# A change to a kernel

A Trainium2 kernel in raw Bass. Each change is traced through the code before it is run; then its result is given, and at the end why.

## The inputs

From the reference program:

~~~python
D_MODEL = 1024
BATCH = 1
SEQ = 256
DEPTH = 2
GRID_W = 64
D_GROUP = 256
N_GROUPS = 4
D_MIX = N_GROUPS * D_GROUP
HEAD_DIM = 64
CONV_A_WIDTH = 31
CONV_B_WIDTH = 3
SWA_Q_HEADS = D_GROUP // HEAD_DIM
SWA_KV_HEADS = 2
SWA_WINDOW = 128
SWA_BLOCK = 128
NA_HEADS = D_GROUP // HEAD_DIM
NA_KH_MAX = 8
NA_KW = 16
ROPE_THETA = 10000.0
EPS = 1e-6
NEG_INF = -1e30
SPLIT_SIZES = (
    D_GROUP, D_GROUP, D_GROUP,
    D_GROUP, D_GROUP, D_GROUP, D_GROUP,
    SWA_Q_HEADS * HEAD_DIM, SWA_KV_HEADS * HEAD_DIM,
    SWA_KV_HEADS * HEAD_DIM, D_GROUP,
    NA_HEADS * HEAD_DIM, NA_HEADS * HEAD_DIM,
    NA_HEADS * HEAD_DIM, D_GROUP,
)
D_IN = sum(SPLIT_SIZES)
D_MIX_2 = D_MODEL
FOX_WIDTH = D_MIX_2 // 4
DIL_WIDTH = D_MIX_2 // 4
HGRN_WIDTH = D_MIX_2 // 2
FOX_HEADS = FOX_WIDTH // HEAD_DIM
DIL_HEADS = DIL_WIDTH // HEAD_DIM
HGRN_EXPAND = 128
HGRN_HEADS = HGRN_WIDTH // HGRN_EXPAND
HGRN_VDIM = HGRN_WIDTH // HGRN_HEADS
HGRN_FDIM = HGRN_HEADS * HGRN_EXPAND
def setup_inputs(seed=0):
    out = dict(first_inputs(seed))
    for name, value in second_inputs(seed + 1).items():
        if name != "x":
            out[name + "_2"] = value
    return out
def setup_inputs(seed=0):
    import zlib
    import numpy as np
    out = dict(_drawn_inputs(seed))
    spreads = {}
    factors = {'conv_a_b': 4.641,
     'ln_a_g': 3.039,
     'ln_a_b': 8.0,
     'swa_sink': 8.0,
     'na_rpb': 5.955,
     'ffn1_norm_2': 4.644,
     'mix_norm_2': 4.104,
     'hgrn_lower_bounds_2': 31.968,
     'hgrn_out_norm_2': 22.678,
     'ffn2_norm_2': 5.581,
     'final_norm_2': 8.283}
    for name, (base, spread) in spreads.items():
        noise = np.random.default_rng([zlib.crc32(name.encode()), seed]).standard_normal(out[name].shape)
        drawn = base * np.exp(spread * noise) if base else spread * noise
        out[name] = jnp.asarray(drawn.astype(out[name].dtype))
    for name, factor in factors.items():
        out[name] = (out[name] * factor).astype(out[name].dtype)
    return out
~~~

## The kernel

This version passes the check below. Parts that the changes do not touch are left out, as marked.

~~~python
from contextlib import ExitStack
import numpy as np
import concourse.bass as bass
from concourse import mybir
F32 = mybir.dt.float32
F32R = mybir.dt.float32r
I32 = mybir.dt.int32
U8 = mybir.dt.uint8
ACT = mybir.ActivationFunctionType
ALU = mybir.AluOpType
X = mybir.AxisListType.X
P = 128
D = 1024
S = 256
KT = D // P
NT = S // P
DEPTH = 2
G = 256
HD = 64
NH = 4
TAPS_A = 31
TAPS_B = 3
PAD_A = TAPS_A // 2
GRID_W = 64
GRID_ROWS = S // GRID_W
RPB_ROWS = 15
RPB_COLS = 31
NA_KW = 16
F = 2816
FT = F // P
RING = 3
EPS = 1e-6
NEG = -1e30
SCALE = HD ** -0.5
LB_FLOOR = 1e-30
LN_SPLIT = 2.0 ** -60
# ... lines 37 to 40 left out
FF_COL = 3 * G
# ... lines 42 to 46 left out
NPROJ = 14
NWOUT = 4
LAYER_1 = NPROJ + NWOUT
FFN = FT + FT // 2
LAYER_2 = 2 * FFN + NPROJ + NWOUT
BASE_2 = DEPTH * LAYER_1
SLOTS = BASE_2 + DEPTH * LAYER_2
FFN_TURNS = (FT // 2 - 1) // 2
TAPS_OF = [4, 4, 2, 2, 2, 2, 3, 3, 3, 3, 3]
assert sum(TAPS_OF) == TAPS_A
BIAS_TAP = 22
GATES_1 = 5
GATES_2 = 4
SC_1, SC_2 = 7, 7
LV_2 = 5
HORDER = [0, 2, 1, 3]
AUX_1, AUX_2 = 9, 29
PROJ_2 = 2 * FT + NPROJ
A_CW, A_CB, A_LG, A_LB, A_BW, A_ROWS = 0, 62, 64, 66, 68, 74
B_HN, B_LB, B_ROWS = 0, 4, 8
B_A, B_L1M, B_C1, B_KS, B_ALL = 8, 12, 16, 20, 24
C_ID, C_ROT1, C_SWAP, C_ROT2, C_COS, C_SIN, C_SWA, C_FOX, C_DIL, C_NA, C_FREQ, NCONST = (
    0, 128, 256, 384, 512, 768, 1024, 1536, 2048, 2560, 2624, 2626)
LEVELS = 7
# ... lines 71 to 100 left out
    col = np.arange(P) % GRID_W
# ... lines 102 to 112 left out
def stacks_kernel(nc, a, out):
    with ExitStack() as ctx:
        def sb(name, shape, dt=F32):
            return ctx.enter_context(nc.sbuf_tensor(name, shape, dt))
        def psum(name, shape):
            return ctx.enter_context(nc.psum_tensor(name, shape, F32))
        def sem(name):
            return ctx.enter_context(nc.semaphore(name))
# ... lines 121 to 128 left out
        proj = sb("proj", [P, NPROJ, 2 * S])
# ... lines 130 to 149 left out
        parB = sb("parB", [P, B_ALL])
# ... lines 151 to 171 left out
        WA = S + 2 * PAD_A
# ... lines 173 to 176 left out
        WB = S + 2
        cb_in = wk[:, o2:o2 + 2 * WB].rearrange("p (c w) -> p c w", c=2)
        tmp_act = [wk[:, q * 2 * S:(q + 1) * 2 * S] for q in range(2)]
        fwd, rev, xq, ex = work[:, 0, :], work[:, 1, :], work[:, 2, :], work[:, 3, :]
# ... lines 181 to 187 left out
        FIRST_CONSTS = 16 * 4
        CONSTS = 16 * (4 + DEPTH)
# ... lines 190 to 193 left out
        scratch = nc.dram_tensor("rpb_rows", (DEPTH * NH * RPB_ROWS, P), F32)
        shifted = nc.dram_tensor("rpb_shifted", (DEPTH * NH * RPB_ROWS, GRID_W, GRID_W), F32).ap()
# ... lines 196 to 199 left out
        pj_read = sem("pj_read")
# ... lines 201 to 207 left out
        par_T = sem("par_T")
        par_ready = sem("par_ready")
        dve_chain = sem("dve_chain")
        act_chain = sem("act_chain")
        pool_chain = sem("pool_chain")
        setup_act, setup_dve = sem("setup_act"), sem("setup_dve")
        angles_ready, sines_ready = sem("angles_ready"), sem("sines_ready")
        x_ready = sem("x_ready")
        ss_ready = sem("ss_ready")
        rstd_ready = sem("rstd_ready")
        xn_ready = sem("xn_ready")
        xT_ready = sem("xT_ready")
        hhi_ready = sem("hhi_ready")
        h_ready = sem("h_ready")
        acc_done = sem("acc_done")
        acc_read = sem("acc_read")
        sc_written, sc_read = sem("sc_written"), sem("sc_read")
        probs_max, probs_exp, sum_ready = sem("probs_max"), sem("probs_exp"), sem("sum_ready")
        pt_written, pt_read = sem("pt_written"), sem("pt_read")
        mix_written, mix_read = sem("mix_written"), sem("mix_read")
        aux_written, aux_read = sem("aux_written"), sem("aux_read")
        o_ready = sem("o_ready")
        yc_ready, yd_ready, yb_ready, ya_ready = sem("yc_ready"), sem("yd_ready"), sem("yb_ready"), sem("ya_ready")
        tanh_ready = sem("tanh_ready")
        gate_done = sem("gate_done")
        qk_ready = sem("qk_ready")
        short_conv = sem("short_conv")
        conv_src, conv_half = sem("conv_src"), sem("conv_half")
        conv_ready = sem("conv_ready")
        ln_ready = sem("ln_ready")
        ln_half = sem("ln_half")
        ln_tanh = sem("ln_tanh")
        act_ready = sem("act_ready")
        prod_ready = sem("prod_ready")
        ff_ready = sem("ff_ready")
        ffz_ready, ffl_ready, foxc_ready = sem("ffz_ready"), sem("ffl_ready"), sem("foxc_ready")
        abs_ready = sem("abs_ready")
        soft_ready = sem("soft_ready")
        soft_used = sem("soft_used")
        rev_ready = sem("rev_ready")
        fr_ready = sem("fr_ready")
        exp_ready = sem("exp_ready")
        xq_ready = sem("xq_ready")
        ho_ready, hms_ready, hon_ready = sem("ho_ready"), sem("hms_ready"), sem("hon_ready")
        yh_ready = sem("yh_ready")
        sp_step, dve_step, pool_step = sem("sp_step"), sem("dve_step"), sem("pool_step")
        out_ready, stored = sem("out_ready"), sem("stored")
        def causal_keys(u):
            return P if u % 2 == 0 else S
        def h_tile(h, b):
            return h[:, (b % 2) * 4:(b % 2 + 1) * 4, (b // 2) * P:(b // 2 + 1) * P]
        def bank(b):
            return big[:, b, :].rearrange("p (k t) -> p k t", t=P)
        def rows_of(w, l):
            return w.rearrange("l (k p) c -> p l k c", p=P)[:, l]
        block = ctx.enter_context(nc.Block())
        @block.sync
        def _(sp):
            def load(base, base3, i, first, second):
                r = i % RING
                sp.wait_ge(lo_ready, base + i + 1)
                sp.sem_inc(sp_step, 1)
                for dst, src in (first, second):
                    sp.dma_start(dst, src).then_inc(raw_in[r], 16)
            def relative_bias(l, s_):
                for r in range(GRID_ROWS):
                    src = shifted.rearrange("n c k -> c n k")[
                        :, bass.ds(l * (NH * RPB_ROWS) + (HORDER[s_] * RPB_ROWS + 7 - r), GRID_ROWS), :]
                    dst = na_bias[(r % 2) * GRID_W:(r % 2 + 1) * GRID_W, r // 2, s_, :]
                    sp.dma_start(dst.rearrange("p (a b) -> p a b", b=GRID_W), src).then_inc(bias_in, 16)
            def mixer(base, l, w_in, w_out, order, cols, wout):
                for i, name in enumerate(order):
                    if order is ORDER_1 and 7 <= i < 7 + NH:
                        sp.wait_ge(shifted_ready, 1)
                        relative_bias(l, i - 7)
                    src = rows_of(w_in, l)[:, :, cols[name]:cols[name] + G]
                    dst = w_raw[:, i % RING, :].rearrange("p (k c) -> p k c", k=KT)
                    load(base, 0, i, (dst[:, 0:4], src[:, 0:4]), (dst[:, 4:8], src[:, 4:8]))
                for j, g in enumerate(wout):
                    src = rows_of(w_out, l)
                    dst = w_raw[:, (NPROJ + j) % RING, :].rearrange("p (k c) -> p k c", k=2)
                    load(base, 0, NPROJ + j, (dst[:, 0], src[:, 2 * g]), (dst[:, 1], src[:, 2 * g + 1]))
            def ffn(base, l, wg, wu, wd):
                def gate_up(b, i, col):
                    dst = w_raw[:, i % RING, :].rearrange("p (k c) -> p k c", k=KT)
                    load(b, 0, i, (dst[:, :, 0:P], rows_of(wg, l)[:, :, bass.ds(col, P)]),
                         (dst[:, :, P:G], rows_of(wu, l)[:, :, bass.ds(col, P)]))
                def down(b, i, tile):
                    dst = w_raw[:, i % RING, :].rearrange("p (k c) -> p k c", k=2)
                    src = wd.rearrange("l (k p) c -> p l k c", p=P)[:, l]
                    load(b, 0, i, (dst[:, 0:1], src[:, bass.ds(tile, 1)]), (dst[:, 1:2], src[:, bass.ds(tile + 1, 1)]))
                gate_up(base, 0, 0)
                gate_up(base, 1, P)
                with sp.Fori(0, FFN_TURNS) as j:
                    for i in range(2, 8):
                        s = (i - 2) // 3
                        if (i - 2) % 3 < 2:
                            gate_up(base + 6 * j, i, j * (4 * P) + (2 + 2 * s + (i - 2) % 3) * P)
                        else:
                            down(base + 6 * j, i, j * 4 + 2 * s)
                down(base, FFN - 1, FT - 2)
            with sp.Fori(0, DEPTH) as l:
                mixer(l * LAYER_1, l, a["w_in"], a["w_out"], ORDER_1, COLS_1, WOUT_1)
            with sp.Fori(0, DEPTH) as l:
                base = l * LAYER_2 + BASE_2
                ffn(base, l, a["ffn1_w_gate_2"], a["ffn1_w_up_2"], a["ffn1_w_down_2"])
                mixer(base + FFN, l, a["w_in_2"], a["w_out_2"], ORDER_2, COLS_2, WOUT_2)
                ffn(base + FFN + LAYER_1, l, a["ffn2_w_gate_2"], a["ffn2_w_up_2"], a["ffn2_w_down_2"])
            for r in range(RING - 1):
                sp.wait_ge(lo_ready, SLOTS + r + 1)
                sp.sem_inc(raw_in[r], 32)
            for t in range(NT):
                sp.wait_ge(out_ready, t + 1)
                sp.dma_start(out[0, t * P:(t + 1) * P, :], x[:, t, :]).then_inc(stored, 16)
            sp.wait_ge(stored, 16 * NT)
        @block.scalar
        def _(act):
            links = [0]
            def link(ins):
                links[0] += 1
                ins.then_inc(act_chain, 1)
                act.wait_ge(act_chain, links[0])
            def relink():
                act.sem_clear(act_chain)
                links[0] = 0
            def round_hi(base, base3, i):
                r = i % RING
                act.wait_ge(raw_in[r], (base3 + i // RING) * 32 + 32)
                act.wait_ge(slot_done, base + i + 1)
                nc.scalar.activation(w_hi[:, r, :], w_raw[:, r, :], ACT.Copy).then_inc(hi_ready, 1)
            def squares(k):
                for t in range(NT):
                    act.wait_ge(x_ready, k * 2 + t + 1)
                    nc.scalar.activation(xn[:, t, :], x[:, t, :], ACT.Square,
                                         accum_out=ss[:, t:t + 1]).then_inc(ss_ready, 1)
            def round_h(gk):
                for b in range(4):
                    act.wait_ge(xT_ready, gk * 4 + b + 1)
                    nc.scalar.activation(h_tile(h_hi, b), bank(b), ACT.Copy).then_inc(hhi_ready, 1)
            def copy_out(base, i, p):
                act.wait_ge(slot_done, base + i + 4)
                nc.scalar.activation(proj[:, p, :], pj[:, p % 2, :], ACT.Copy).then_inc(pj_read, 1)
            def gate_tanh(p, g):
                act.wait_ge(gate_done, g + 1)
                nc.scalar.activation(tanh[:], proj[:, p, :], ACT.Tanh, scale=0.5).then_inc(tanh_ready, 1)
            def softmax_exp(un, u, has_sink, keys=S):
                act.wait_ge(probs_max, un + u + 1)
                c = 4 * (u % 2)
                for h in range(NH):
                    pr = probs[:, u % 2, h * S:h * S + keys]
                    ins = nc.scalar.activation(pr, pr, ACT.Exp, bias=neg_max[:, c + h:c + h + 1],
                                               accum_out=row_sum[:, c + h:c + h + 1])
                if has_sink:
                    ins = nc.scalar.activation(sink_e, sink_e, ACT.Exp)
                ins.then_inc(probs_exp, 1)
            def pt_copy(un, u, mx, keys=S):
                act.wait_ge(pt_written, un + u + 3)
                act.wait_ge(mix_written, mx + 1)
                dst, src = pT[:], big[:, 2:4, :].rearrange("p a b -> p (a b)")
                nc.scalar.activation(dst.rearrange("p (h k) -> p h k", k=S)[:, :, 0:keys],
                                     src.rearrange("p (h k) -> p h k", k=S)[:, :, 0:keys], ACT.Copy).then_inc(pt_read, 1)
            def load_gain(k):
                act.dma_start(gain[:], a["gains"][k].partition_broadcast(P)).then_inc(gain_in, 16)
            def load_rest():
                act.dma_start(cst[:, C_COS:NCONST], a["consts"][:, C_COS:NCONST]).then_inc(const_in, 16)
                act.wait_ge(par_T, 1)
                act.dma_start(pos_i, a["positions_2"][0].partition_broadcast(P)).then_inc(const_in, 16)
                for dst, src in (
                        (masks_in, a["masks"]),
                        (foxb_all[:], a["fox_forget_bias_2"].rearrange("l h -> h l"))):
                    act.dma_start(dst, src, allow_slow_non_contiguous=True).then_inc(const_in, 16)
                for l in range(DEPTH):
                    act.dma_start(wff_all[:, l, :].rearrange("p (k c) -> p k c", k=KT),
                                  rows_of(a["w_in_2"], l)[:, :, FF_COL:FF_COL + NH]).then_inc(const_in, 16)
            act.dma_start(x[:], a["x"][0].rearrange("(t p) d -> p t d", p=P)).then_inc(x_in, 16)
            act.dma_start(rows[0:A_ROWS, 0:DEPTH, :], a["rows_1"].rearrange("l r p -> r l p")).then_inc(rows_in, 16)
# ... lines 384 to 403 left out
            with act.Fori(0, DEPTH) as l:
# ... lines 405 to 409 left out
                for i, name in enumerate(ORDER_1):
                    copy_out(base, i, i)
                    round_hi(base, base3, i + RING)
                    if name == "a_v":
                        act.wait_ge(pj_read, l * NPROJ + i + 3)
                        gate_tanh(i, l * GATES_1 + gates)
                        gates += 1
                    if name in ("c_z", "d_z", "b_z", "a_z"):
                        act.wait_ge(pj_read, l * NPROJ + i + 3)
                        gate_tanh(i, l * GATES_1 + gates)
                        gates += 1
# ... lines 421 to 426 left out
                load_gain(l + 1)
                act.wait_ge(gate_done, l * GATES_1 + GATES_1 + 1)
                act.wait_ge(ln_ready, l + 1)
                nc.scalar.activation(tanh[:], conv_acc.rearrange("p c w -> p (c w)"), ACT.Tanh,
# ... lines 431 to 435 left out
            load_gain(DEPTH + 1)
            def ffn(k, base, base3, pbase):
                squares(k)
                round_h(k - 1)
                load_gain(k + 1)
                round_hi(base, base3, RING - 1)
                def evacuate(b, pb, i, g, parity):
                    act.wait_ge(slot_done, b + i + 4)
                    act.wait_ge(prod_ready, pb + g + 1)
                    nc.scalar.activation(tmp_act[parity][:, 0:S], pj[:, parity, 0:S], ACT.Silu)
                    nc.scalar.activation(tmp_act[parity][:, S:2 * S], pj[:, parity, S:2 * S],
                                         ACT.Copy).then_inc(pj_read, 1)
                for g in range(2):
                    evacuate(base, pbase, g, g, g)
                    round_hi(base, base3, g + RING)
                with act.Fori(0, FFN_TURNS) as j:
                    for i in range(2, 8):
                        s = (i - 2) // 3
                        if (i - 2) % 3 < 2:
                            g = 2 + 2 * s + (i - 2) % 3
                            evacuate(base + 6 * j, pbase + 4 * j, i, g, g % 2)
                        round_hi(base + 6 * j, base3 + 2 * j, i + RING)
            with act.Fori(0, DEPTH) as l:
# ... lines 459 to 467 left out
                for i, name in enumerate(ORDER_2):
                    lv = i - LV_2
                    if 0 <= lv <= LEVELS:
                        half_n = 1 << lv
                        act.wait_ge(fr_ready, l * 8 + lv + 1)
                        act.wait_ge(xq_ready, l * 8 + lv + 1)
                        for side, src in ((1, fwd), (0, rev)):
# ... lines 475 to 485 left out
                    if name == "hf1":
                        act.wait_ge(abs_ready, l + 1)
                        link(nc.scalar.activation(xq, xq, ACT.Exp))
                        nc.scalar.activation(xq, xq, ACT.Ln, bias=1.0).then_inc(soft_ready, 1)
                    if name == "hq0":
                        act.wait_ge(soft_used, l + 1)
                        nc.scalar.activation(ex, ex, ACT.Exp, scale=-1.0).then_inc(soft_ready, 1)
                        nc.scalar.activation(xq, xq, ACT.Exp)
                        link(nc.scalar.activation(ffz[:, 1, :], ffz[:, 1, :], ACT.Exp))
                        nc.scalar.activation(xq, xq, ACT.Ln, bias=1.0).then_inc(soft_ready, 1)
                        nc.scalar.activation(ffz[:, 1, :], ffz[:, 1, :], ACT.Ln, bias=1.0).then_inc(ffl_ready, 1)
                    for q in {"hq1": (i - 1, i), "hg0": (i,), "hg1": (i,)}.get(name, ()):
                        act.wait_ge(pj_read, own_copy)
                        gate_tanh(q, l * GATES_2 + DEPTH * GATES_1 + gates)
                        gates += 1
# ... lines 501 to 512 left out
        def _(dve):
            links = [0]
            def link(ins):
                links[0] += 1
                ins.then_inc(dve_chain, 1)
                dve.wait_ge(dve_chain, links[0])
            def relink():
                dve.sem_clear(dve_chain)
                links[0] = 0
            v = nc.vector
            def split_lo(base, i):
                r = i % RING
                dve.wait_ge(hi_ready, base + i + 1)
                v.tensor_tensor(w_lo[:, r, :], w_raw[:, r, :], w_hi[:, r, :].bitcast(F32),
                                ALU.subtract).then_inc(lo_ready, 1)
            def split_y(src, kt, cols, ready, count):
                hi = y_hi[:, kt:kt + 2, cols] if src.shape[1] == 2 else y_hi[:, kt, cols]
                lo = y_lo[:, kt:kt + 2, cols] if src.shape[1] == 2 else y_lo[:, kt, cols]
                link(v.tensor_copy(hi, src))
                v.tensor_tensor(lo, src, hi.bitcast(F32), ALU.subtract).then_inc(ready, 1)
                dve.wait_ge(ready, count)
            def scaled(k, out_of):
                dve.wait_ge(gain_in, k * 16 + 16)
                for b in range(4):
                    t, c = b // 2, slice((b % 2) * 512, (b % 2 + 1) * 512)
                    if b % 2 == 0:
                        dve.wait_ge(rstd_ready, k * 2 + t + 1)
                    yield b, v.scalar_tensor_tensor(out=out_of[:, t, c], in0=x[:, t, c], scalar=rstd[:, t:t + 1],
                                                    in1=gain[:, c], op0=ALU.mult, op1=ALU.mult)
            def norm(k, gk):
                for _, ins in scaled(k, xn):
                    ins.then_inc(xn_ready, 1)
                for b in range(4):
                    dve.wait_ge(hhi_ready, gk * 4 + b + 1)
                    v.tensor_tensor(h_tile(h_lo, b), bank(b), h_tile(h_hi, b).bitcast(F32),
                                    ALU.subtract).then_inc(h_ready, 1)
            def add_to_x(section, factor):
                for b in range(4):
                    dve.wait_ge(acc_done, section * 4 + b + 1)
                    xs = x[:, b // 2, (b % 2) * 512:(b % 2 + 1) * 512]
                    ins = v.scalar_tensor_tensor(out=xs, in0=big[:, b, :], scalar=factor, in1=xs,
                                                 op0=ALU.mult, op1=ALU.add)
                    if b % 2:
                        ins.then_inc(x_ready, 1)
            def soft(un, u, bias, has_sink, keys=S):
# ... lines 558 to 567 left out
                if has_sink:
                    link(ins)
                    link(v.scalar_tensor_tensor(out=nm, in0=sink[:], scalar=-1.0, in1=nm, op0=ALU.mult, op1=ALU.min))
                    ins = v.tensor_tensor(sink_e, sink[:], nm, ALU.add)
                ins.then_inc(probs_max, 1)
            def finish(un, u, has_sink):
                c = 4 * (u % 2)
                dve.wait_ge(probs_exp, un + u + 1)
                if has_sink:
                    link(v.tensor_tensor(row_sum[:, c:c + 4], row_sum[:, c:c + 4], sink_e, ALU.add))
                link(v.reciprocal(row_inv[:, c:c + 4], row_sum[:, c:c + 4]))
            def normed_output(un, u):
                c = 4 * (u % 2)
                dve.wait_ge(mix_written, un + u + 2)
                for s_, h in enumerate(HORDER):
                    ins = v.tensor_scalar(o_tm[:, h * HD:(h + 1) * HD], mix[:, h * HD:(h + 1) * HD],
                                          row_inv[:, c + s_:c + s_ + 1], None, ALU.mult)
                ins.then_inc(mix_read, 1)
            def rotate(n, q, cos, sin, width, out):
                w = width * S
                view = "p (c s) -> p c s"
                shape = [P, width, S]
                dve.wait_ge(aux_written, n + 1)
                v.tensor_tensor(tmp[:, 0:w].rearrange(view, s=S), aux[:, 0:w].rearrange(view, s=S),
                                sin.unsqueeze(1).to_broadcast(shape), ALU.mult).then_inc(aux_read, 1)
                link(v.tensor_tensor(out.rearrange(view, s=S), q.rearrange(view, s=S),
                                     cos.unsqueeze(1).to_broadcast(shape), ALU.mult))
                dve.wait_ge(aux_read, n + 2)
                v.tensor_tensor(out, out, tmp[:, 0:w], ALU.add).then_inc(qk_ready, 1)
# ... lines 597 to 642 left out
            with dve.Fori(0, DEPTH) as l:
                relink()
                base, un, ax = l * LAYER_1, l * 4, [0]
                AX = lambda: l * AUX_1 + ax[0]
                def step_aux():
                    n = AX()
                    ax[0] += 1
                    return n
                norm(l, l)
                for i in range(1, RING):
                    split_lo(base, i)
                v.tensor_copy(parA[:], parA_all[:, l, :])
                for s_, h in enumerate(HORDER):
                    v.tensor_copy(sink[:, s_:s_ + 1], sink_all[:, bass.ds(l * NH + h, 1)])
                link(v.memset(bn_raw[:], 0.0))
                link(v.tensor_scalar(parA[:, A_CW:A_CB], parA[:, A_CW:A_CB], 0.5, None, ALU.mult))
                def own(i):
                    dve.wait_ge(pj_read, l * NPROJ + i + 3)
                def taps(j0, j1):
                    for j in range(j0, j1):
                        w = parA[:, A_CW + 2 * j:A_CW + 2 * j + 1]
                        src = conv_in[:, 0, j:j + S]
                        if j == 0:
                            link(v.tensor_scalar(conv_acc[:, 0], src, w, parA[:, A_CB:A_CB + 1], ALU.mult, ALU.add))
                        else:
                            link(v.scalar_tensor_tensor(out=conv_acc[:, 0], in0=src, scalar=w, in1=conv_acc[:, 0],
                                                        op0=ALU.mult, op1=ALU.add))
                gates = 0
                ix = {n: i for i, n in enumerate(ORDER_1)}
                two = "p (c s) -> p c s"
                def gated_y(u, kt):
                    n = step_aux()
                    g = proj[:, ix["c_z"] if u < 2 else ix["d_z"], :].rearrange(two, s=S)
                    cols = slice((u % 2) * P, (u % 2 + 1) * P)
                    yv = y_f[:, 0:2 * P].rearrange("p (c s) -> p c s", s=P)
                    dve.wait_ge(aux_written, n + 1)
                    v.scalar_tensor_tensor(out=yv, in0=aux[:, 0:2 * P].rearrange("p (c s) -> p c s", s=P), scalar=0.5,
                                           in1=g[:, :, cols], op0=ALU.mult, op1=ALU.mult).then_inc(aux_read, 1)
                    dve.wait_ge(aux_read, n + 2)
                    split_y(yv, kt, cols, yc_ready if u < 2 else yd_ready, l * 2 + u % 2 + 1)
                lnx = proj[:, ix["a_v"], :].rearrange("p (t c) -> p t c", t=NT)
                for i, name in enumerate(ORDER_1):
# ... lines 685 to 702 left out
                    if name in ("a_v", "c_z", "d_z", "b_z", "a_z"):
                        dve.wait_ge(tanh_ready, l * GATES_1 + gates + 1)
                        gates += 1
                        if name == "a_v":
                            v.scalar_tensor_tensor(out=conv_in[:, :, PAD_A:PAD_A + S], in0=tanh[:].rearrange(two, s=S),
                                                   scalar=1.0, in1=proj[:, ix["a_u"], :].rearrange(two, s=S),
                                                   op0=ALU.add, op1=ALU.mult).then_inc(gate_done, 1)
                            dve.wait_ge(gate_done, l * GATES_1 + gates + 1)
                            dve.sem_inc(conv_src, 1)
                        else:
                            v.scalar_tensor_tensor(out=proj[:, i, :], in0=tanh[:], scalar=1.0, in1=proj[:, i, :],
                                                   op0=ALU.add, op1=ALU.mult).then_inc(gate_done, 1)
                            dve.wait_ge(gate_done, l * GATES_1 + gates + 1)
                    if i == 4:
                        dve.wait_ge(const_in, CONSTS)
# ... lines 718 to 768 left out
            def ffn(k, section, base, pjb, pb):
                norm(k, k - 1)
                for i in range(1, RING):
                    split_lo(base, i)
                def activation(pj_n, g, parity):
                    dve.wait_ge(pj_read, pj_n + 3)
                    yv = y_f[:, parity * S:(parity + 1) * S]
                    link(v.tensor_tensor(yv, tmp_act[parity][:, 0:S], tmp_act[parity][:, S:2 * S], ALU.mult))
                    hi, lo = y_hi[:, g % 4, :], y_lo[:, g % 4, :]
                    link(v.tensor_copy(hi, yv))
                    v.tensor_tensor(lo, yv, hi.bitcast(F32), ALU.subtract).then_inc(prod_ready, 1)
                activation(pjb, 0, 0)
                split_lo(base, RING)
                activation(pjb + 1, 1, 1)
                with dve.Fori(0, FFN_TURNS) as j:
                    relink()
                    for i in range(2, 8):
                        s = (i - 2) // 3
                        split_lo(base + 6 * j, i - 1 + RING)
                        if (i - 2) % 3 < 2:
                            g = 2 + 2 * s + (i - 2) % 3
                            activation(pjb + 4 * j + g, g, g % 2)
                relink()
                add_to_x(section, 0.5)
            with dve.Fori(0, DEPTH) as l:
# ... lines 794 to 807 left out
                def next_aux():
                    ax2[0] += 1
                    n = l * AUX_2 + DEPTH * AUX_1 + ax2[0] - 1
                    dve.wait_ge(aux_written, n + 1)
                    dve.sem_inc(dve_step, 1)
                    return n
                def plain_y(u, kt):
                    next_aux()
                    cols = slice((u % 2) * P, (u % 2 + 1) * P)
                    src = aux[:, 0:2 * P].rearrange("p (c s) -> p c s", s=P)
                    split_y(src, kt, cols, yc_ready if u < 2 else yd_ready, l * 2 + 2 * DEPTH + u % 2 + 1)
                    dve.sem_inc(aux_read, 1)
                def factors(lv):
                    hn = 1 << lv
                    side = lambda b, s_: b.rearrange("p (n s h) -> p n s h", s=2, h=hn)[:, :, s_]
                    dve.wait_ge(exp_ready, l * 8 + lv + 1)
                    v.tensor_tensor(side(xq, 1), side(qq, 1), side(ex, 1), ALU.mult)
                    v.tensor_tensor(side(xq, 0), side(kk, 0), side(ex, 0), ALU.mult).then_inc(xq_ready, 1)
                def take_level(mask, tile):
                    next_aux()
                    v.copy_predicated(at_in[:, tile], masks[:, mask, :].unsqueeze(1).to_broadcast([P, NH, P]),
                                      aux[:].rearrange("p (h t) -> p h t", h=NH)).then_inc(aux_read, 1)
                def minus_abs(out_, z):
                    return v.scalar_tensor_tensor(out=out_, in0=z, scalar=-1.0, in1=z, op0=ALU.mult, op1=ALU.min)
                def head(b, h):
                    return b[:, h * S:(h + 1) * S]
                kk = proj[:, 0:2, :].rearrange("p a b -> p (a b)")
                qq = proj[:, 2:4, :].rearrange("p a b -> p (a b)")
                gates = 0
                for i, name in enumerate(ORDER_2):
                    pl = i - LV_2 - 1
                    if 0 <= pl < LEVELS:
                        for t in range(NT):
                            take_level(pl, t)
                    if i == 1:
                        dve.wait_ge(pj_read, pj2 + (2 * 1 + 1 + FT + 1))
                        minus_abs(xq, kk).then_inc(abs_ready, 1)
                    if pl == LEVELS:
                        next_aux()
                        v.tensor_copy(at_x[:].rearrange("p h t -> p (h t)"), aux[:]).then_inc(aux_read, 1)
                    if -1 <= pl < LEVELS:
                        factors(pl + 1)
                    if pl == LEVELS:
                        take_level(LEVELS, 0)
                        plain_y(3, 2)
                        take_level(LEVELS, 1)
                    split_lo(mb, i + RING)
                    if i == 0:
                        next_aux()
                        v.tensor_copy(ffs[:], aux[:, 0:NT * NH].rearrange("p (t h) -> p t h", t=NT)).then_inc(aux_read, 1)
                    if i == 1:
                        next_aux()
                        v.tensor_scalar(ffz[:, 0, :], aux[0:NH, 0:S], foxb[:], None, ALU.add).then_inc(aux_read, 1)
                        dve.wait_ge(aux_read, l * AUX_2 + DEPTH * AUX_1 + ax2[0] + 1)
                        minus_abs(ffz[:, 1, :], ffz[:, 0, :])
                        dve.wait_ge(soft_ready, l * 3 + 1)
                        v.scalar_tensor_tensor(out=fwd, in0=kk, scalar=0.0, in1=xq, op0=ALU.min, op1=ALU.subtract)
                        link(v.scalar_tensor_tensor(out=ex, in0=kk, scalar=0.0, in1=xq, op0=ALU.max, op1=ALU.add))
                        for h in range(NH):
                            ins = v.tensor_scalar(head(xq, h), head(fwd, h), parB[:, B_C1 + h:B_C1 + h + 1], None, ALU.add)
                        link(ins)
                        minus_abs(xq, xq).then_inc(soft_used, 1)
                    if i == 2:
                        dve.wait_ge(soft_ready, l * 3 + 2)
                        for h in range(NH):
                            v.tensor_scalar(head(kk, h), head(ex, h), parB[:, B_KS + h:B_KS + h + 1], None, ALU.mult)
                    for q in (i - 1, i) if name == "hq1" else ():
                        dve.wait_ge(tanh_ready, l * GATES_2 + DEPTH * GATES_1 + gates + 1)
                        gates += 1
                        v.scalar_tensor_tensor(out=proj[:, q, :], in0=tanh[:], scalar=1.0, in1=proj[:, q, :],
                                               op0=ALU.add, op1=ALU.mult).then_inc(gate_done, 1)
                    if i == 3:
                        dve.wait_ge(soft_ready, l * 3 + 3)
                        for h in range(NH):
                            ins = v.tensor_scalar(head(fwd, h), head(fwd, h), parB[:, B_L1M + h:B_L1M + h + 1],
                                                  parB[:, B_A + h:B_A + h + 1], ALU.add, ALU.max)
                        link(ins)
                        link(v.tensor_tensor(fwd, fwd, xq, ALU.add))
                        dve.wait_ge(rev_ready, l + 1)
                        dve.sem_inc(fr_ready, 1)
                    if name in ("hg0", "hg1"):
                        dve.wait_ge(tanh_ready, l * GATES_2 + DEPTH * GATES_1 + gates + 1)
                        gates += 1
                        for h in range(2):
                            nw = B_HN + 2 * (gates - 3) + h
                            ins = v.tensor_scalar(proj[:, i, h * S:(h + 1) * S], tanh[:, h * S:(h + 1) * S], 1.0,
                                                  parB[:, nw:nw + 1], ALU.add, ALU.mult)
                        ins.then_inc(gate_done, 1)
                    if i == 5:
                        dve.wait_ge(ffl_ready, l + 1)
                        link(v.scalar_tensor_tensor(out=ffz[:, 0, :], in0=ffz[:, 0, :], scalar=0.0, in1=ffz[:, 1, :],
                                                    op0=ALU.min, op1=ALU.subtract))
                        link(v.memset(ffz[:, 1, :], 1.0))
                        link(v.tensor_tensor_scan(ffz[:, 2, :], ffz[:, 1, :], ffz[:, 0, :], 0.0, ALU.mult, ALU.add))
                        link(v.tensor_scalar(fox_c[:, 0, :], ffz[:, 2, :], 1.0 / SCALE, None, ALU.mult))
                        v.tensor_scalar(fox_c[:, 1, :], fox_c[:, 0, :], -1.0, None, ALU.mult).then_inc(foxc_ready, 1)
                    u = i - SC_2
                    if 0 <= u - 1 < 4:
# ... lines 906 to 947 left out
        def _(pool):
            g = nc.gpsimd
            links = [0]
            def link(ins):
                links[0] += 1
                ins.then_inc(pool_chain, 1)
                pool.wait_ge(pool_chain, links[0])
            def relink():
                pool.sem_clear(pool_chain)
                links[0] = 0
            def inverse_root(out_, sums, scratch_, count, n, ready):
                link(g.tensor_scalar(scratch_, sums, 1.0 / count, EPS, ALU.mult, ALU.add))
                g.tensor_tensor(out_, scratch_, minus_half[:, 0:n], ALU.pow).then_inc(ready, 1)
            def norm(k):
                for t in range(NT):
                    c = slice(t, t + 1)
                    pool.wait_ge(ss_ready, k * 2 + t + 1)
                    pool.sem_inc(pool_step, 1)
                    inverse_root(rstd[:, c], ss[:, c], ms[:, c], D, 1, rstd_ready)
# ... lines 967 to 981 left out
            with pool.Fori(0, DEPTH) as l:
# ... lines 983 to 1003 left out
                cbx = b_c.rearrange(two, s=S)
                pool.wait_ge(pj_read, l * NPROJ + ORDER_1.index("b_x") + 3)
                pool.sem_inc(pool_step, 1)
                link(g.tensor_tensor(cb_in[:, :, 1:1 + S], cbx, b_x.rearrange(two, s=S), ALU.mult))
                for j in range(TAPS_B):
                    for c in range(2):
# ... lines 1010 to 1013 left out
                        else:
                            link(g.tensor_scalar(prod[c], src, w, None, ALU.mult))
                            link(g.tensor_tensor(cbx[:, c], cbx[:, c], prod[c], ALU.add))
                pool.wait_ge(pj_read, l * NPROJ + ORDER_1.index("b_b") + 3)
                pool.sem_inc(pool_step, 1)
                g.tensor_tensor(b_c, b_c, b_b, ALU.mult).then_inc(short_conv, 1)
# ... lines 1020 to 1023 left out
            with pool.Fori(0, DEPTH) as l:
# ... lines 1025 to 1041 left out
                norm(l * 3 + 4)
                g.memset(rev, 0.0).then_inc(rev_ready, 1)
                for lv in range(LEVELS):
                    hn = 1 << lv
# ... lines 1046 to 1050 left out
                    g.tensor_tensor(f[:, :, 1], f[:, :, 1], f[:, :, 0, hn - 1:hn].to_broadcast(shape),
                                    ALU.add).then_inc(fr_ready, 1)
                pool.wait_ge(ho_ready, l + DEPTH + 1)
                pool.sem_inc(pool_step, 1)
# ... lines 1055 to 1058 left out
        def _(pe):
            t_ = nc.tensor
            def product(o, a_hi, a_lo, b_hi, b_lo, first, last):
                t_.matmul(o, a_hi, b_hi, start=first, stop=False, skip_group_check=True)
                t_.matmul(o, a_hi, b_lo, start=False, stop=False, skip_group_check=True)
                return t_.matmul(o, a_lo, b_hi, start=False, stop=last, skip_group_check=True)
            def slot(i, k):
                r = i % RING
                return (w_hi[:, r, :].rearrange("p (k c) -> p k c", k=k),
                        w_lo[:, r, :].rearrange("p (k c) -> p k c", k=k))
            def project(base, i, q, bank, kind, between=None, gk=None):
                hi, lo = slot(i, KT)
                pe.wait_ge(lo_ready, base + i + 4)
                pe.wait_ge(pj_read, q + 1)
                for half in range(2):
                    if half and between:
# ... lines 1075 to 1093 left out
                ins.then_inc(slot_done, 1)
            def tm_sum(base, i, first, last, kts, between=None):
                hi, lo = slot(i, 2)
                for b in range(4):
# ... lines 1098 to 1111 left out
            def norm(k, gk):
                for b in range(4):
                    pe.wait_ge(xn_ready, gk * 4 + b + 1)
                    for j in range(4):
                        kt = (b % 2) * 4 + j
                        ins = t_.transpose(big[:, b, j * P:(j + 1) * P], xn[:, b // 2, kt * P:(kt + 1) * P], ident)
                    ins.then_inc(xT_ready, 1)
                pe.wait_ge(h_ready, gk * 4 + 3)
# ... lines 1120 to 1132 left out
            def turn_probs(n, u, keys=S):
                pe.wait_ge(probs_exp, n + 1)
                pe.wait_ge(pt_read, n + 1)
                for j in range(0, 2 * NH, S // keys):
                    ins = t_.transpose(big[:, 2 + j // 4, (j % 4) * P:(j % 4 + 1) * P],
                                       probs[:, u % 2, j * P:(j + 1) * P], ident)
                ins.then_inc(pt_written, 1)
            def values(n, v_of, keys=S):
                pe.wait_ge(pt_read, n + 2)
                pe.wait_ge(mix_read, n + 1)
                for s_, h in enumerate(HORDER):
                    for kt in range(keys // P):
                        ins = t_.matmul(mix[:, h * HD:(h + 1) * HD], pT[:, (2 * s_ + kt) * P:(2 * s_ + kt + 1) * P],
                                        v_of(h, kt), start=kt == 0, stop=kt == keys // P - 1, skip_group_check=True)
                ins.then_inc(mix_written, 1)
# ... lines 1148 to 1154 left out
            with pe.Fori(0, DEPTH) as l:
# ... lines 1156 to 1158 left out
                def aux_free():
                    pe.wait_ge(aux_read, l * AUX_1 + n_aux[0] + 1)
                    n_aux[0] += 1
                norm(l, l)
                for i, name in enumerate(ORDER_1):
                    kind = {"c_kv": "KV", "d_v": "TM"}.get(name, "FM")
                    def second_key():
                        aux_free()
                        pe.wait_ge(qk_ready, l * 2 + 2)
                        t_.matmul(aux[:, 0:S], swap, kc[:, 0, :], start=True, stop=True).then_inc(aux_written, 1)
                    project(base, i, l * NPROJ + i, i % 2, kind, second_key if i == 7 else None,
                            l if i == 0 else None)
                    if i in (4, 5):
                        aux_free()
                        src = "c_q" if i == 4 else "c_kv"
                        pe.wait_ge(pj_read, l * NPROJ + ix[src] + 3)
                        for c in range(2 if i == 4 else 1):
                            ins = t_.matmul(aux[:, c * S:(c + 1) * S], rot1, proj[:, ix[src], c * S:(c + 1) * S],
# ... lines 1177 to 1188 left out
                        def half(b, h):
                            return b[(h % 2) * HD:(h % 2 + 1) * HD]
# ... lines 1191 to 1205 left out
                def conv_to_tm():
                    aux_free()
                    pe.wait_ge(conv_ready, l + 1)
                    for t in range(NT):
                        for c in range(2):
                            at = t * S + c * P
                            ins = t_.transpose(aux[:, at:at + P], conv_acc[:, c, t * P:(t + 1) * P], ident)
                    ins.then_inc(aux_written, 1)
                def ln_to_fm():
                    aux_free()
                    lnx = proj[:, ix["a_v"], :].rearrange("p (t c) -> p t c", t=NT)
                    for t in range(NT):
                        for c in range(2):
                            at = c * S + t * P
                            ins = t_.transpose(aux[:, at:at + P], lnx[:, t, c * P:(c + 1) * P], ident)
                    ins.then_inc(aux_written, 1)
                for j, grp in enumerate(WOUT_1):
                    sem_, per = [(ya_ready, 1), (yb_ready, 1), (yc_ready, 2), (yd_ready, 2)][grp]
                    pe.wait_ge(sem_, l * per + per)
                    pe.wait_ge(lo_ready, base + NPROJ + j + 4)
                    tm_sum(base, NPROJ + j, j == 0, j == NWOUT - 1, 2 * grp, {0: {2: conv_to_tm}, 1: {2: ln_to_fm}}.get(j))
            def ffn(k, base, q, pb):
                norm(k, k - 1)
                project(base, 0, q, 0, "FM", gk=k - 1)
                project(base, 1, q + 1, 1, "FM")
                def down(b, i, pbj, d, first, last):
                    pe.wait_ge(prod_ready, pbj + 2 * d + 4)
                    pe.wait_ge(lo_ready, b + i + 4)
                    tm_sum(b, i, first, last, (2 * d) % 4)
                for i in range(2, 8):
                    s = (i - 2) // 3
                    if (i - 2) % 3 < 2:
                        gg = 2 + 2 * s + (i - 2) % 3
                        project(base, i, q + gg, gg % 2, "FM")
                    else:
                        down(base, i, pb, s, s == 0, False)
                with pe.Fori(1, FFN_TURNS) as j:
                    for i in range(2, 8):
                        s = (i - 2) // 3
                        if (i - 2) % 3 < 2:
                            gg = 2 + 2 * s + (i - 2) % 3
                            project(base + 6 * j, i, q + 4 * j + gg, gg % 2, "FM")
                        else:
                            down(base + 6 * j, i, pb + 4 * j, s, False, False)
                pe.wait_ge(prod_ready, pb + FT + 2)
                pe.wait_ge(lo_ready, base + FFN - 1 + 4)
                tm_sum(base, FFN - 1, False, True, (FT - 2) % 4)
# ... lines 1253 to 1260 left out
                def aux_free():
                    pe.wait_ge(aux_read, ax0 + n_aux2[0] + 1)
                    n_aux2[0] += 1
                def level_tile(key, query, tk, tq):
                    aux_free()
                    for h in range(NH):
                        ins = t_.matmul(aux[:, h * P:(h + 1) * P], key[:, h * S + tk * P:h * S + (tk + 1) * P],
                                        query[:, h * S + tq * P:h * S + (tq + 1) * P], start=True, stop=True)
                    ins.then_inc(aux_written, 1)
                for i, name in enumerate(ORDER_2):
                    pl = i - LV_2 - 1
                    def diagonal(t):
                        level_tile(kk, qq, t, t)
                    def first_tile():
                        pe.wait_ge(xq_ready, l * 8 + pl + 2)
                        level_tile(xq, xq, 0, 0 if pl < LEVELS else 1)
# ... lines 1277 to 1304 left out
                    def half(name_, h):
                        return proj[(h % 2) * HD:(h % 2 + 1) * HD, ix[name_], (h // 2) * S:(h // 2 + 1) * S]
# ... lines 1307 to 1329 left out
                def hgrn_out(t):
                    aux_free()
                    for h in range(NH):
                        vh = [proj[:, ix["hi0"] + h // 2, tk * S + (h % 2) * P:tk * S + (h % 2 + 1) * P] for tk in range(2)]
                        o = aux[:, h * P:(h + 1) * P]
                        if t == 1:
                            t_.matmul(o, at_x[:, h, :], vh[0], start=True, stop=False, skip_group_check=True)
                        ins = t_.matmul(o, at_in[:, t, h, :], vh[t], start=t == 0, stop=True, skip_group_check=True)
                    ins.then_inc(aux_written, 1)
                def w_out(j, between=None):
                    grp = WOUT_2[j]
                    pe.wait_ge(lo_ready, mb + NPROJ + j + 4)
                    sem_, value = [(yc_ready, l * 2 + 2 * DEPTH + 2), (yd_ready, l * 2 + 2 * DEPTH + 2),
                                   (yh_ready, l * 2 + 1), (yh_ready, l * 2 + 2)][grp]
                    pe.wait_ge(sem_, value)
                    tm_sum(mb, NPROJ + j, j == 0, j == NWOUT - 1, 2 * grp, between)
# ... lines 1346 to 1359 left out
_INS = ["x", "w_in", "w_out", "swa_sink", "na_rpb", "positions_2", "ffn1_w_gate_2", "ffn1_w_up_2", "ffn1_w_down_2",
        "w_in_2", "fox_forget_bias_2", "w_out_2", "ffn2_w_gate_2", "ffn2_w_up_2", "ffn2_w_down_2"]
def kernel(**inputs):
# ... lines 1363 to 1378 left out
    for name, arr in given.items():
        arrays[f"in_{name}"] = arr
        handles[name] = nc.dram_tensor(f"in_{name}", arr.shape, mybir.dt.from_np(arr.dtype), kind="ExternalInput").ap()
    out = nc.dram_tensor("out", (1, S, D), F32, kind="ExternalOutput").ap()
# ... lines 1383 to 1386 left out
~~~

## The check

Each version is built for the chip and then run in the instruction-level simulator with its race detector on. The run must end, and the outputs must be finite and agree with the reference within bounds. A version can fail by a data race, a semaphore race, a deadlock, NaN or inf, wrong values, a read of memory that it has not written, or a refusal by the build. The simulator fills memory that was never written with NaN and refuses most reads of bytes that still belong to an earlier tile. The race detector takes semaphore waits and drains, with what follows from them, as order. Queue order serves between TensorE's matmuls and transposes, except in the row-tile case below; on another engine it does not order a compute instruction's write after an earlier compute instruction's read, whatever the distance. It also counts as data races, when nothing orders them, two engines on one PSUM bank and 32-partition quadrant, reads included; two matmuls from different row tiles of one tiling mode into one bank and quadrant; and two Pool instructions in which different Q7 cores both read or both write the same 16 partitions, the cores being counted from each operand's start partition. A wait on an engine's compute instruction covers its earlier compute instructions. Most reads of SBUF or PSUM bytes last written under another tensor's name are refused, padding included.

## Change 1, to the kernel above

~~~diff
--- before.py
+++ after.py
@@ -220,13 +220,11 @@
         hhi_ready = sem("hhi_ready")
         h_ready = sem("h_ready")
         acc_done = sem("acc_done")
-        acc_read = sem("acc_read")
         sc_written, sc_read = sem("sc_written"), sem("sc_read")
-        probs_max, probs_exp, sum_ready = sem("probs_max"), sem("probs_exp"), sem("sum_ready")
+        probs_max, probs_exp = sem("probs_max"), sem("probs_exp")
         pt_written, pt_read = sem("pt_written"), sem("pt_read")
         mix_written, mix_read = sem("mix_written"), sem("mix_read")
         aux_written, aux_read = sem("aux_written"), sem("aux_read")
-        o_ready = sem("o_ready")
         yc_ready, yd_ready, yb_ready, ya_ready = sem("yc_ready"), sem("yd_ready"), sem("yb_ready"), sem("ya_ready")
         tanh_ready = sem("tanh_ready")
         gate_done = sem("gate_done")
@@ -237,10 +235,8 @@
         ln_ready = sem("ln_ready")
         ln_half = sem("ln_half")
         ln_tanh = sem("ln_tanh")
-        act_ready = sem("act_ready")
         prod_ready = sem("prod_ready")
-        ff_ready = sem("ff_ready")
-        ffz_ready, ffl_ready, foxc_ready = sem("ffz_ready"), sem("ffl_ready"), sem("foxc_ready")
+        ffl_ready, foxc_ready = sem("ffl_ready"), sem("foxc_ready")
         abs_ready = sem("abs_ready")
         soft_ready = sem("soft_ready")
         soft_used = sem("soft_used")
@@ -263,7 +259,7 @@
         block = ctx.enter_context(nc.Block())
         @block.sync
         def _(sp):
-            def load(base, base3, i, first, second):
+            def load(base, i, first, second):
                 r = i % RING
                 sp.wait_ge(lo_ready, base + i + 1)
                 sp.sem_inc(sp_step, 1)
@@ -282,20 +278,20 @@
                         relative_bias(l, i - 7)
                     src = rows_of(w_in, l)[:, :, cols[name]:cols[name] + G]
                     dst = w_raw[:, i % RING, :].rearrange("p (k c) -> p k c", k=KT)
-                    load(base, 0, i, (dst[:, 0:4], src[:, 0:4]), (dst[:, 4:8], src[:, 4:8]))
+                    load(base, i, (dst[:, 0:4], src[:, 0:4]), (dst[:, 4:8], src[:, 4:8]))
                 for j, g in enumerate(wout):
                     src = rows_of(w_out, l)
                     dst = w_raw[:, (NPROJ + j) % RING, :].rearrange("p (k c) -> p k c", k=2)
-                    load(base, 0, NPROJ + j, (dst[:, 0], src[:, 2 * g]), (dst[:, 1], src[:, 2 * g + 1]))
+                    load(base, NPROJ + j, (dst[:, 0], src[:, 2 * g]), (dst[:, 1], src[:, 2 * g + 1]))
             def ffn(base, l, wg, wu, wd):
                 def gate_up(b, i, col):
                     dst = w_raw[:, i % RING, :].rearrange("p (k c) -> p k c", k=KT)
-                    load(b, 0, i, (dst[:, :, 0:P], rows_of(wg, l)[:, :, bass.ds(col, P)]),
+                    load(b, i, (dst[:, :, 0:P], rows_of(wg, l)[:, :, bass.ds(col, P)]),
                          (dst[:, :, P:G], rows_of(wu, l)[:, :, bass.ds(col, P)]))
                 def down(b, i, tile):
                     dst = w_raw[:, i % RING, :].rearrange("p (k c) -> p k c", k=2)
                     src = wd.rearrange("l (k p) c -> p l k c", p=P)[:, l]
-                    load(b, 0, i, (dst[:, 0:1], src[:, bass.ds(tile, 1)]), (dst[:, 1:2], src[:, bass.ds(tile + 1, 1)]))
+                    load(b, i, (dst[:, 0:1], src[:, bass.ds(tile, 1)]), (dst[:, 1:2], src[:, bass.ds(tile + 1, 1)]))
                 gate_up(base, 0, 0)
                 gate_up(base, 1, P)
                 with sp.Fori(0, FFN_TURNS) as j:
@@ -656,8 +652,6 @@
                     v.tensor_copy(sink[:, s_:s_ + 1], sink_all[:, bass.ds(l * NH + h, 1)])
                 link(v.memset(bn_raw[:], 0.0))
                 link(v.tensor_scalar(parA[:, A_CW:A_CB], parA[:, A_CW:A_CB], 0.5, None, ALU.mult))
-                def own(i):
-                    dve.wait_ge(pj_read, l * NPROJ + i + 3)
                 def taps(j0, j1):
                     for j in range(j0, j1):
                         w = parA[:, A_CW + 2 * j:A_CW + 2 * j + 1]
@@ -851,6 +845,15 @@
                         take_level(LEVELS, 0)
                         plain_y(3, 2)
                         take_level(LEVELS, 1)
+                    if i == 3:
+                        dve.wait_ge(soft_ready, l * 3 + 3)
+                        for h in range(NH):
+                            ins = v.tensor_scalar(head(fwd, h), head(fwd, h), parB[:, B_L1M + h:B_L1M + h + 1],
+                                                  parB[:, B_A + h:B_A + h + 1], ALU.add, ALU.max)
+                        link(ins)
+                        link(v.tensor_tensor(fwd, fwd, xq, ALU.add))
+                        dve.wait_ge(rev_ready, l + 1)
+                        dve.sem_inc(fr_ready, 1)
                     split_lo(mb, i + RING)
                     if i == 0:
                         next_aux()
@@ -876,15 +879,6 @@
                         gates += 1
                         v.scalar_tensor_tensor(out=proj[:, q, :], in0=tanh[:], scalar=1.0, in1=proj[:, q, :],
                                                op0=ALU.add, op1=ALU.mult).then_inc(gate_done, 1)
-                    if i == 3:
-                        dve.wait_ge(soft_ready, l * 3 + 3)
-                        for h in range(NH):
-                            ins = v.tensor_scalar(head(fwd, h), head(fwd, h), parB[:, B_L1M + h:B_L1M + h + 1],
-                                                  parB[:, B_A + h:B_A + h + 1], ALU.add, ALU.max)
-                        link(ins)
-                        link(v.tensor_tensor(fwd, fwd, xq, ALU.add))
-                        dve.wait_ge(rev_ready, l + 1)
-                        dve.sem_inc(fr_ready, 1)
                     if name in ("hg0", "hg1"):
                         dve.wait_ge(tanh_ready, l * GATES_2 + DEPTH * GATES_1 + gates + 1)
                         gates += 1
~~~

### Trace

1. The hunks in order.
- Semaphore names `acc_read`, `sum_ready`, `o_ready`, `act_ready`, `ff_ready` and `ffz_ready` go. The names beside them stay.
- `load` loses its `base3` parameter, and its four call sites drop the literal `0`.
- The DVE helper `own(i)` goes.
- In the second-stack DVE loop, the `if i == 3` block moves from after the `hq1` gates to before `split_lo(mb, i + RING)`. It touches `fwd` (work 0), `xq` (work 2), `parB`, `soft_ready`, `rev_ready`, `fr_ready` and `dve_chain`.

2. Is a removed semaphore still used? The printed lines hold no wait or increment on any of the six. PE waits `prod_ready`, `xq_ready`, `probs_exp` and `pt_read`; the pool waits `ho_ready`. Left-out lines (parts of `project`, `scores`, `soft`, `tm_sum`) cannot be searched, and nothing printed points to them. Fewer semaphores also move away from the limit.

3. Does `load` keep its meaning? Its body reads `r = i % RING`, `sp.wait_ge(lo_ready, base + i + 1)`, `sp.sem_inc(sp_step, 1)` and the two DMAs. `base3` is never read. The calls become `load(base, i, ...)`, `load(base, NPROJ + j, ...)` and `load(b, i, ...)` twice, each with four arguments for four parameters. Addresses and counts are unchanged.

4. Is `own` called? The printed DVE loop writes its waits out. A call could sit in left-out lines, such as 685 to 702 or 718 to 768. No printed line calls it, so no finding rests there.

5. Next, deadlock from the moved block. At i = 3 DVE now waits `soft_ready >= l*3 + 3` before `split_lo(mb, 6)`. For l = 0 the value is 3. ACT raises 1 in `hf1` (i = 1) and then 2 and 3 in `hq0`. `kk` is proj 0:2 and `qq` is proj 2:4, so `hq0` is i = 2. That branch waits `soft_used >= 1`, given by DVE at i = 1. Nothing in it needs weight slot 6 split. In addition, `split_lo(mb, 6)` waits `hi_ready` of slot 6, which by the first stack's pattern `round_hi(base, base3, i + RING)` is an ACT instruction of i = 3, after the third `soft_ready`. The new wait is met no later than the old one.

6. `rev_ready >= l + 1`: the pool issues `norm(l * 3 + 4)` and then `g.memset(rev, 0.0).then_inc(rev_ready, 1)`. The matching DVE norm of this mixer needs the same `rstd_ready`, so the pool reaches the memset without slot 6. Layer 1 needs 2, from the second memset. No cycle forms.

7. Are `fwd` and `xq` ready at the new place? `fwd` is written at i = 1 and followed there by `link`s. `xq` is last written by ACT's `Ln`, whose increment is the third `soft_ready`. The block's own `link(ins)` orders `fwd` before `fwd + xq`, and the second `link` puts the sum before `sem_inc(fr_ready, 1)`. Reading `parB` is unaffected. `fr_ready` still gets one DVE and seven pool increments per layer, 8 in all.

8. What did the block's waits cover in the old place? Old order at i = 3: `split_lo`, the gate on proj 2, the gate on proj 3, then `link(ins)` twice. A wait on an engine's compute instruction covers its earlier compute instructions, so those links completed both gates. New order: block with its links, `split_lo`, gate on proj 2, gate on proj 3. No link follows the gates. The gates increment only `gate_done`, and unlike the first stack there is no `dve.wait_ge(gate_done, ...)` after them.

9. Who reads the gated values next? At i = LV_2 = 5, pl = -1, so `factors(0)` runs: `v.tensor_tensor(side(xq, 1), side(qq, 1), side(ex, 1), ALU.mult)`. `qq` is proj 2 and 3, so this is a DVE read of bytes that DVE wrote at i = 3.

10. Is the gate on proj 2 covered? After it DVE waits for the second tanh. ACT's second `gate_tanh` first waits `gate_done >= g + 1`, which is the increment of the first gate. That chain returns to DVE, so proj 2 is ordered.

11. Is the gate on proj 3 covered? Its `gate_done` increment is awaited by ACT only before the next tanh, for `hg0`. If `hg0` were at i = 4, DVE's `tanh_ready` wait there would close the matter. ORDER_2 is left out. However, `SC_2 = 7` starts scores at i = 7, with the third unit at 9, so attention projections, some needing rotation, have to fill the middle positions. `hg0` at 4 looks unlikely, though it is not excluded.

12. The other waits before `factors(0)`:
- At i = 4, `split_lo(mb, 7)` waits `hi_ready`, an ACT rounding that needs `raw_in` and `slot_done` of slot 4. PE's project of slot 4 needs `lo_ready` from DVE i = 1 and `pj_read`.
- At i = 5, `factors(0)` waits `exp_ready >= l*8 + 1`. The ACT side waits `fr_ready >= l*8 + 1` and `xq_ready >= l*8 + 1`. The first DVE increment of `fr_ready` now precedes the gates, so it no longer carries them.
- The link chain at `if i == 5` comes after `factors(0)`.
- `split_lo(mb, 7)` increments `lo_ready` after the gate, but no printed wait returns it to DVE before `factors(0)`.

So printed lines give no path from the proj 3 gate to its read.

13. Does queue order suffice? The Trainium skill's VectorE page says that the DRAIN after an op does not make a same-engine read-after-write safe, and that a semaphore or one intervening DVE op removes the stale read measured. `split_lo(mb, 7)` does intervene, so silicon would probably read fresh data. The check takes waits and drains as order, and queue order off TensorE is not said to serve. The access would then count as unordered even where the values come out right.

14. PE readers of `qq`: `diagonal(t)` is `level_tile(kk, qq, t, t)`, and its call site is left out. DVE consumes mask `LEVELS` at i = 13, after the first tile whose PE side waits `xq_ready` for a late level. By then many round trips cover the gates. The `kk` write at i = 2 is still followed by the block's links, before `factors(0)`.

15. Weighing. The deletions are inert in the printed code, and no deadlock appears. The fault met first is the loss of the link behind the proj 3 gate: `factors(0)` reads proj 3 with no semaphore path. It is certain on every schedule if `hg0` is later than i = 4, if no left-out link stands at i = 3 or 4, and if the detector wants a wait for a DVE read after a DVE write. The forecast is a data race, held with moderate confidence because those three points are not printed.

Verdict before the run: it fails with a data race (chance of passing: 40 in 100).

### Result

The version failed with a data race.

~~~text
RaceCondition: Single-core race (core 0)
READ(proj) without proper synchronization with prior op WRITE(proj) which is DVE instruction #473, but this READ is only synchronized with DVE instructions through #472.
Prior Instruction I-2756 : DVE TensorScalarPtr wait:S[tanh_ready]>=R[DVE_tmp_2753] out=[dt.float32@proj_set+1536:[[7168, 128], [1, 512]]] in=[dt.float32@tanh_set:[[512, 128], [1, 512]], 1, dt.float32@proj_set+1536:[[7168, 128], [1, 512]]] op0=AluOpType.add reverse0=False op1=AluOpType.mult reverse1=False apply_transpose=False is_tensor_scalar_addr=False is_scalar_tensor_tensor=True is_tensor_tensor_scan=False negate_second_output=False  update:S[gate_done]++1
Current Instruction I-2766 : DVE TensorTensor wait:S[exp_ready]>=R[DVE_tmp_2763] out=[dt.float32@work_set+2049:[[4096, 128], [2, 512]]] in=[dt.float32@proj_set+1025:[[7168, 128], [2, 512]], dt.float32@work_set+3073:[[4096, 128], [2, 512]]] op=AluOpType.mult 
~~~

## Trying a fix

Step 12 found this fault. The write, DVE #473 (I-2756), is the gate on proj 3, starting at `proj_set+1536`; the read, I-2766, is `factors(0)` taking `side(qq, 1)` from `proj_set+1025`, 512 values at step 2. Synchronization reaches only #472; a wait on `gate_done` is missing.

~~~diff
--- before.py
+++ after.py
@@ -880,4 +880,5 @@
                         v.scalar_tensor_tensor(out=proj[:, q, :], in0=tanh[:], scalar=1.0, in1=proj[:, q, :],
                                                op0=ALU.add, op1=ALU.mult).then_inc(gate_done, 1)
+                        dve.wait_ge(gate_done, l * GATES_2 + DEPTH * GATES_1 + gates + 1)
                     if name in ("hg0", "hg1"):
                         dve.wait_ge(tanh_ready, l * GATES_2 + DEPTH * GATES_1 + gates + 1)
~~~

The wait follows `gates += 1`, so its count is one initial unit plus every gate issued, as in the first stack. For l = 0 it asks for 12 and then 13, and each gate supplies its own unit, so no deadlock arises. The later `gate_done` increments follow the wait on DVE. The moved block stays where the change put it. The remaining risk is another access, in left-out lines, that relied on the old links; the printed ones remain covered. Chance of passing: 92 in 100.

The patched version passed the check.

The run confirms that the wait closes the unordered read and that no second fault shows; it was not run on a chip. The patch cures the fault for the check and keeps the whole change. Inside the loop it also waits after the first gate, which was already ordered through ACT, so one wait after the loop would serve. The single initial unit of `gate_done` is likely: its source is left out, and the first stack's counts imply it.

## Why change 1 failed

The rule comes from the check: off TensorE, a DVE read after a DVE write needs a wait or drain, or what follows from one. Before the change, the two `link` waits of the `if i == 3` block stood behind both gates and covered them. The Trainium skill's VectorE page agrees that the DRAIN is no fence, but says that one intervening DVE op removed the measured stale read; `split_lo(mb, 7)` intervenes.

On a chip. Only the checker objects to this; by the code and the pages no harm to the result on a chip follows (not run).

The trace in hindsight. The forecast was right. Steps 8 to 12 decided it and hold.

Step 11 rested on the left-out ORDER_2 and held it unlikely that `hg0` is at i = 4. The result settles this, since a `tanh_ready` wait there would have covered the second gate. It also settles step 15's doubt about a left-out link, and step 13's about whether the detector wants a wait despite the DVE op between. Step 4's unseen calls of `own` and step 2's unseen semaphore uses raised no build error. The trace named no second fault, and the patched version passed.

To carry over. When a block of DVE instructions with chained waits is moved ahead of other DVE instructions, list the reads and writes that those waits used to complete, and look for another wait, or a path of waits, between each of them and the next access that conflicts with it.
